# A change to a kernel

A Trainium2 kernel in Tile. Each change is traced through the code before it is run; then its result is given, and at the end why.

## The inputs

From the reference program:

~~~python
D_MODEL = 1024
BATCH = 1
SEQ = 256
DEPTH = 2
N_Q_HEADS = 8
N_KV_HEADS = 2
HEAD_DIM = 128
Q_GROUP = N_Q_HEADS // N_KV_HEADS
ATTN_WIDTH = N_Q_HEADS * HEAD_DIM
KV_WIDTH = N_KV_HEADS * HEAD_DIM
ROPE_AXIS_DIM = HEAD_DIM // 2
ROPE_THETA = 10000.0
GRID_W = 64
Q_BLOCK = 128
LRU_WIDTH = D_MODEL
LRU_BLOCKS = 8
LRU_BLOCK_W = LRU_WIDTH // LRU_BLOCKS
CONV_WIDTH = 4
CONV_PAD_LEFT = 2
CONV_PAD_RIGHT = 1
LRU_C = 8.0
N_BRANCHES = 2
IN_WIDTH = ATTN_WIDTH + 2 * KV_WIDTH + 2 * LRU_WIDTH + N_BRANCHES * D_MODEL
D_FF = 2816
N_EXPERTS = 8
TOP_K = 2
EXPERT_FF = 3584
N_DENSE = (DEPTH + 1) // 2
N_MOE = DEPTH // 2
N_MOD = 6
NORM_EPS = 1e-6
kernel_name = "hybrid_rglru_gqa_axialrope_moe_encoder"
~~~

The reference program's inputs, by name, type and shape:

~~~text
x: float32 [1, 256, 1024]
c: float32 [1, 1024]
w_mod: float32 [2, 1024, 6144]
b_mod: float32 [2, 6144]
w_in: float32 [2, 1024, 5632]
q_norm_gain: float32 [2, 128]
k_norm_gain: float32 [2, 128]
conv_w: float32 [2, 4, 1024]
conv_b: float32 [2, 1024]
lru_w_a: float32 [2, 2, 8, 128, 128]
lru_b_a: float32 [2, 2, 1024]
lru_w_x: float32 [2, 2, 8, 128, 128]
lru_b_x: float32 [2, 2, 1024]
lru_lambda: float32 [2, 2, 1024]
w_o_attn: float32 [2, 1024, 1024]
w_o_lru: float32 [2, 1024, 1024]
w_out: float32 [2, 1024, 1024]
ffn_w_gate: float32 [1, 1024, 2816]
ffn_w_up: float32 [1, 1024, 2816]
ffn_w_down: float32 [1, 2816, 1024]
router_w: float32 [1, 1024, 8]
router_b: float32 [1, 8]
moe_w_gate: float32 [1, 8, 1024, 3584]
moe_w_up: float32 [1, 8, 1024, 3584]
moe_w_down: float32 [1, 8, 3584, 1024]
final_gain: float32 [1024]
~~~

## The kernel

This version passes the check below. Parts that the changes do not touch are left out, as marked.

~~~python
import contextlib
import numpy as np
import concourse.bass as bass
import concourse.tile as tile
from concourse import mybir
from concourse.bass import ds
F32 = mybir.dt.float32
F32R = mybir.dt.float32r
I32 = mybir.dt.int32
U32 = mybir.dt.uint32
AF = mybir.ActivationFunctionType
OP = mybir.AluOpType
AX = mybir.AxisListType
T = 256
D = 1024
ND = D // 128
IN_W = 5632
D_FF = 2816
NE = 8
E_FF = 3584
EPS = 1e-6
GRID_W = 64
_CW, _CB, _BA, _BX, _LAM, _BM = 0, 32, 40, 56, 72, 88
_LV = 136
_VC = 2 * _LV
_VR = _VC + 8
NV = _VR + 64
_ID, _IOTA = 0, 128
NC_ = 256
def trunk(tc, a, out, dbg=None):
    nc = tc.nc
    ctx = contextlib.ExitStack()
    cst = ctx.enter_context(tc.tile_pool(name="cst", bufs=1))
    wts = ctx.enter_context(tc.tile_pool(name="wts", bufs=1))
    act = ctx.enter_context(tc.tile_pool(name="act", bufs=1))
    psp = ctx.enter_context(tc.tile_pool(name="psp", bufs=1, space=bass.MemoryType.PSUM))
    ctx.enter_context(tc.manual_schedule())
    V, S, PE, G = nc.vector, nc.scalar, nc.tensor, nc.gpsimd
    def place3(dt):
        return wts.tile([128, 2048], dt, name="raw3", tag="raw3", bufs=1)
    raws = [place3(F32) if i == 3 else wts.tile([128, 2048], F32, name=f"raw{i}") for i in range(7)]
    wls = [wts.tile([128, 2048], F32R, name=f"wl{i}") for i in range(2)]
    SLOTS = {"rawa": raws[:3], "lru": raws[4:6], "mod": raws[5:], "mod1": raws[6:], "first": raws[1:],
             "wh": [wts.tile([128, 2048], F32R, name=f"wh{i}") for i in range(3)],
             "wl": wls}
    turn = {n: 0 for n in [*SLOTS, "wla", "raw"]}
    def slot(n):
        turn[n] += 1
        return SLOTS[n][(turn[n] - 1) % len(SLOTS[n])]
    BUFS = {"big": 7, "big2": 1, "t4k": 4, "t2k": 5, "t1k": 3, "cs": 2, "rsq": 2, "smq": 2}
    def buf(tag, shape, dt=F32, name=None):
        return act.tile(list(shape), dt, name=name or tag, tag=tag, bufs=BUFS.get(tag, 1))
    def big(name, dt=F32, shape=(128, ND, T)):
        return buf("big", shape, dt, name)
    def pm(name, shape):
        return psp.tile(shape, F32, name=name, tag="m", bufs=4)
    def pd(name, shape):
        return psp.tile(shape, F32, name=name, tag="d", bufs=4)
    def axpy(m, r, w):
        V.scalar_tensor_tensor(out=m, in0=r, scalar=w, in1=m, op0=OP.mult, op1=OP.add)
    def load(src, tag, q=None, halves=False):
        r = slot(tag)
        for c in ((slice(0, 1024), slice(1024, 2048)) if halves else (slice(0, 2048),)):
            (q or nc.sync).dma_start(out=r[:, c], in_=src[:, c])
        return r
    def split_act(hi, lo, src):
        S.copy(hi, src)
        V.tensor_tensor(out=lo, in0=src, in1=hi.bitcast(F32), op=OP.subtract)
    class Unit:
        pre = post = None
        halves = False
        keep = False
        mm_last = False
        def __init__(self, src, mm_hi, mm_lo, post=None):
            self.src, self.mm_hi, self.mm_lo, self.post = src, mm_hi, mm_lo, post
    ON_V, ON_G = [(V, 0, 2048)], [(G, 0, 2048)]
    BOTH = [(V, 0, 1408), (G, 1408, 2048)]
    HALVES = [(V, 0, 704), (G, 704, 1024), (V, 1024, 1728), (G, 1728, 2048)]
    class Run:
        def __init__(self, units, raw, wl, nxt=(), carry=((), {}, {}), engs=None, extra={}):
            self.units, self.tag, self.wl, self.nxt, self.engs, self.extra = units, raw, wl, nxt, engs or (ON_V,), extra
            self.la = len(SLOTS[wl]) - 1
            self.pe_at, self.ev_at, self.on = {}, {}, {}
            self.raw, self.hi, self.lo = list(carry[0]), dict(carry[1]), dict(carry[2])
            self.i = 0
        def total(self):
            return len(self.units) + len(self.nxt)
        def carry(self):
            n = len(self.units)
            return (self.raw[n:],) + tuple({j - n: v for j, v in d.items() if j >= n} for d in (self.hi, self.lo))
        def at(self, u, pe=None, ev=None):
            if pe:
                self.pe_at.setdefault(u, []).append(pe)
            if ev:
                self.ev_at.setdefault(u, []).append(ev)
        def defer(self, pe=None, ev=None, d=1):
            self.at(self.i + d, pe, ev)
        def place(self, j):
            return j - sum(x < j for x in self.extra)
        def ahead(self, i):
            n = len(self.raw)
            while n in self.extra or self.place(n) < self.place(i + self.la + 1) + len(SLOTS[self.tag]):
                n += 1
            return n
        def loads(self, upto):
            while len(self.raw) < min(upto, self.total()):
                j, n = len(self.raw), len(self.units)
                src = self.units[j].src if j < n else self.nxt[j - n]
                if j in self.extra:
                    nc.sync.dma_start(out=self.extra[j], in_=src)
                    self.raw.append(self.extra[j])
                else:
                    self.raw.append(load(src, self.tag, halves=self.halves(j)))
        def halves(self, j):
            return j < len(self.units) and self.units[j].halves
        def make_hi(self, j):
            if j < self.total() and j not in self.hi:
                self.hi[j] = slot("wh")
                for c in ((slice(0, 1024), slice(1024, 2048)) if self.halves(j) else (slice(0, 2048),)):
                    S.copy(self.hi[j][:, c], self.raw[j][:, c])
        def make_lo(self, j):
            if j < self.total() and j not in self.lo:
                self.lo[j] = slot(self.wl)
                for eng, c0, c1 in HALVES if self.halves(j) else self.on.get(j, self.engs[j % len(self.engs)]):
                    eng.tensor_tensor(out=self.lo[j][:, c0:c1], in0=self.raw[j][:, c0:c1],
                                      in1=self.hi[j][:, c0:c1].bitcast(F32), op=OP.subtract)
        def start(self):
            self.loads(len(SLOTS[self.tag]))
            for j in range(self.la + 1):
                self.make_hi(j)
            for j in range(self.la):
                self.make_lo(j)
        def go(self, upto=None):
            upto = len(self.units) if upto is None else upto
            while self.i < upto:
                i = self.i
                u = self.units[i]
                if i and self.units[i - 1].post:
                    self.units[i - 1].post()
                if u.pre:
# ... lines 141 to 144 left out
                self.make_lo(i + self.la)
                self.loads(self.ahead(i))
                u.mm_hi(self.hi[i])
                if not u.keep:
                    self.make_hi(i + self.la + 1)
                for f in self.pe_at.pop(i, []):
                    f()
                u.mm_lo(self.lo[i])
                if not u.mm_last:
                    self.make_hi(i + self.la + 1)
                for f in self.ev_at.pop(i, []):
                    f()
                self.i += 1
            if upto == len(self.units) and self.units[-1].post:
                self.units[-1].post()
    vec = cst.tile([128, NV], F32, name="vec")
    nc.sync.dma_start(out=vec, in_=a["vecs"])
    xT = act.tile([128, ND, T], F32, name="xT", tag="xT", bufs=1)
    con = cst.tile([128, NC_], F32, name="con")
    ones = cst.tile([128, 128], F32, name="ones")
    V.memset(ones, 1.0)
    eps = cst.tile([128, 1], F32, name="eps")
# ... lines 167 to 169 left out
    cact = cst.tile([128, 8], F32, name="cact")
    modc = [cst.tile([128, 48], F32, name=f"modc{l}") for l in range(2)]
    g2row = cst.tile([128, D], F32, name="g2row")
    class Mod:
        def __init__(self, l, i, row=False, bank=pd):
            self.l, self.i, self.row, self.bank = l, i, row, bank
            self.r = [None, None]
        def load1(self, hv, q=None, tag="mod"):
            self.r[hv] = load(a["w_mod"][self.l, self.i, hv], tag, q)
        def acc(self, k):
            r = self.r[k // 4][:, (k % 4) * 512:(k % 4 + 1) * 512]
            if k == 0:
                self.m = buf("macc", [128, 512])
                G.tensor_tensor(out=self.m, in0=r, in1=cact[:, 0:1].to_broadcast([128, 512]), op=OP.mult)
            elif k < 4:
                G.tensor_tensor(out=r, in0=r, in1=cact[:, k:k + 1].to_broadcast([128, 512]), op=OP.mult)
                G.tensor_tensor(out=self.m, in0=self.m, in1=r, op=OP.add)
            else:
                axpy(self.m, r, cact[:, k:k + 1])
        def half0(self):
            r = [self.r[0][:, k * 512:(k + 1) * 512] for k in range(4)]
            self.m = buf("t4k", [128, 512], name="macc1")
            V.tensor_scalar(self.m, r[0], cact[:, 0:1], None, op0=OP.mult)
            axpy(self.m, r[1], cact[:, 1:2])
            for k in (2, 3):
                S.activation(r[k], r[k], AF.Identity, scale=cact[:, k:k + 1])
            G.tensor_tensor(out=r[2], in0=r[2], in1=r[3], op=OP.add)
        def half1(self):
            V.tensor_tensor(out=self.m, in0=self.m, in1=self.r[0][:, 1024:1536], op=OP.add)
            r = [self.r[1][:, k * 512:(k + 1) * 512] for k in range(4)]
            S.activation(r[3], r[3], AF.Identity, scale=cact[:, 7:8])
            for k in range(3):
                axpy(self.m, r[k], cact[:, 4 + k:5 + k])
            V.tensor_tensor(out=self.m, in0=self.m, in1=r[3], op=OP.add)
        def sums(self):
            if self.row:
                self.p = self.bank("modrow", [128, 512])
                PE.matmul(self.p, ones, self.m, start=True, stop=True)
                return
            self.p = self.bank("modp", [128, 4])
            for j in range(4):
                PE.matmul(self.p[:, j:j + 1], self.m[:, j * 128:(j + 1) * 128], ones[:, 0:1], start=True, stop=True)
        def done(self):
            l, i, p = self.l, self.i, self.p
            if self.row:
                h = (i - 10) * 512
                V.tensor_tensor(out=g2row[:, h:h + 512], in0=p, in1=g2row[:, h:h + 512], op=OP.add)
                return
            c = modc[l][:, 4 * i:4 * i + 4]
            b = vec[:, l * _LV + _BM + 4 * i:l * _LV + _BM + 4 * i + 4]
            part = i // 2
            V.scalar_tensor_tensor(out=c, in0=p, scalar=1.0 if part in (1, 4) else 0.0, in1=b, op0=OP.add, op1=OP.add)
            if part == 2:
                V.tensor_scalar(c, c, 0.5, None, op0=OP.mult)
    def mod_task(run, u0, m, n, tag="mod", late=0):
        run.at(u0 - 1, ev=lambda: m.load1(0, G, tag))
        if tag != "mod1":
            run.at(u0 - 1, ev=lambda: m.load1(1, G, tag))
        for k in range(4):
            run.at(u0, ev=lambda k=k: m.acc(k))
        if tag == "mod1":
            run.at(u0 - 1 + n // 2, ev=lambda: m.load1(1, G, tag))
        for k in range(4, 8):
            run.at(u0 + n - 1, ev=lambda k=k: m.acc(k))
        run.at(u0 + n + late, pe=m.sums, ev=m.done)
    def modcol(l, part, f):
        return modc[l][:, part * 8 + f:part * 8 + f + 1]
# ... lines 237 to 253 left out
    class Norm:
        def __init__(self, bank=pd, rw=None):
            self.p, self.bank, self.rw = None, bank, rw
        def square(self, f):
            sq = buf("t1k", [128, T], name="sq")
            S.activation(sq, xT[:, f, :], AF.Square)
            return sq
        def sums(self, f, sq, n=ND):
            if self.p is None:
                self.p = self.bank("ssq", [128, 9, 2])
            kw = dict(stop=(f == n - 1), skip_group_check=True)
            for t in range(2):
                PE.matmul(self.p[:, 8, t:t + 1], sq[:, t * 128:(t + 1) * 128], ones[:, 0:1],
                          start=(f == 0 and t == 0), **kw)
                if self.rw:
                    PE.matmul(self.p[:, 0:8, t], xT[:, f, t * 128:(t + 1) * 128], self.rw()[:, f, :], start=False, **kw)
        def table(self):
            d = buf("sqt", [128, 1])
            S.activation(d, eps, AF.Sqrt)
        def root(self, p=None):
            p = self.p[:, 8, :] if p is None else p
            self.rs = y = buf("rsy", [128, 2])
            m, u = buf("rqm", [128, 2]), buf("rqu", [128, 2])
            S.activation(y, p, AF.Sqrt, scale=1.0 / D, bias=eps)
            V.tensor_scalar(m, p, 1.0 / D, EPS, op0=OP.mult, op1=OP.add)
            V.reciprocal(y, y)
            V.tensor_tensor(out=u, in0=y, in1=y, op=OP.mult)
            V.scalar_tensor_tensor(out=u, in0=u, scalar=-0.5, in1=m, op0=OP.mult, op1=OP.mult)
            V.scalar_tensor_tensor(out=y, in0=u, scalar=1.5, in1=y, op0=OP.add, op1=OP.mult)
        def scale(self, bank):
            self.root()
            dg = buf("t1k", [128, 2, 128], name="dg")
            V.tensor_tensor(out=dg, in0=ident[:, None, :].to_broadcast([128, 2, 128]),
                            in1=self.rs[:, :, None].to_broadcast([128, 2, 128]), op=OP.mult)
            self.rb = bank("rb", [128, T])
            PE.matmul(self.rb, ones, dg.rearrange("p t n -> p (t n)"), start=True, stop=True)
        def split(self, l, sh, sc):
            self.hh, self.hl = big("hh", F32R), big("hl", F32R)
            self.part(l, sh, sc, range(ND))()
            return self.hh, self.hl
        def part(self, l, sh, sc, fs, late=4, room=None):
            prev = []
            def low():
                f, h = prev.pop(0)
                V.scalar_tensor_tensor(out=self.hl[:, f, :], in0=h, scalar=modcol(l, sh, f),
                                       in1=self.hh[:, f, :].bitcast(F32), op0=OP.add, op1=OP.subtract)
            def lows():
                while prev:
                    low()
            for f in fs:
# ... lines 304 to 307 left out
                prev.append((f, h))
                if len(prev) == late:
                    low()
            return lows
    def unit_T(src, x, use, last=False, new=False):
        st = {}
        kw = dict(skip_group_check=True)
        def part(fs, w, parts, first):
            w = w.rearrange("p (k f) -> p k f", k=ND)
            for k in range(ND):
                for f in fs:
                    for v, xv in enumerate(parts):
                        PE.matmul(st["p"][f][:, 0, :], w[:, k, f * 128:(f + 1) * 128], xv[:, k, :],
                                  start=(f == fs[0] and k == 0 and v == 0 and first), stop=(not first and k == ND - 1), **kw)
        def mm_hi(w):
            st["w"] = w
            if last:
                st["p"] = [pm("gt", [128, 1, T]), pm("gt", [128, 1, T])]
            else:
                p = pm("gt", [128, 2, T])
                st["p"] = [p[:, 0:1, :], p[:, 1:2, :]]
                st["all"] = p
            xh, xl = x()
            part((0,) if last else (0, 1), w, (xh,) if new else (xh, xl), True)
        def mm_lo(w):
            xh, xl = x()
            if last:
                part((0,), w, (xh,), False)
                use(st["p"][0], 0)
                part((1,), st["w"], (xh, xl), True)
                part((1,), w, (xh,), False)
                use(st["p"][1], 1)
                return
            part((0, 1), w, (xh,), False)
            if new:
                part((0, 1), st["w"], (xl,), False)
        un = Unit(src, mm_hi, mm_lo, None if last else lambda: use(st["all"]))
        un.keep, un.mm_last = last or new, last
        return un
    def units_tok(src, x, use):
        st = {}
        def half(hv):
            def go(w, parts, first, last):
                for kk in range(4):
                    for t in range(2):
                        for v, xv in enumerate(parts):
                            PE.matmul(st["p"][t], xv[:, 4 * hv + kk, t * 128:(t + 1) * 128], w[:, kk * 512:(kk + 1) * 512],
                                      start=(first and kk == 0 and v == 0), stop=(last and kk == 3))
            def mm_hi(w):
                if hv == 0:
                    st["p"] = [pm("gk", [128, 512]) for _ in range(2)]
                go(w, x(), hv == 0, False)
            def mm_lo(w):
                go(w, x()[:1], False, hv == 1)
            return Unit(src[hv], mm_hi, mm_lo, (lambda: use(st["p"])) if hv else None)
        return [half(0), half(1)]
    MIX = 34
    def mixer(l, nrm, run, U):
        vb = l * _LV
        M = {}
        w_T, w_tok = a["w_in_T"][l], a["w_in_tok"][l]
        units = run.units
        def h():
            return M["hh"], M["hl"]
# ... lines 372 to 425 left out
        def lru(hf, u_load, u_gate, u_root, u_scan):
            n0 = 4 * hf
            K = {}
            def fetch():
                K["w"] = load(a["lru_w"][l, hf], "lru").rearrange("p (g e n j) -> p g e n j", g=2, e=2, n=4)
            def gate_pe(e, j):
                def go():
                    p = K["p", e, j] = pd("gate", [128, 2, T])
                    for g in range(2):
                        PE.matmul(p[:, g, :], K["w"][:, g, e, j, :], M["xc"][:, n0 + j, :], start=True, stop=True)
                return go
            def gate_ev(e, j):
# ... lines 438 to 454 left out
            def root():
                for e in range(2):
                    tr, ti, la = K[e]
                    S.activation(tr, tr, AF.Sqrt)
                    V.scalar_tensor_tensor(out=tr, in0=la, scalar=1.0, in1=tr, op0=OP.add, op1=OP.mult)
            def scan(e):
                def go():
                    tr, ti, la = K[e]
                    if hf == 0 and e == 0:
                        M["hs"] = big("hs")
                    hs = M["hs"][:, n0:n0 + 4, :]
# ... lines 466 to 478 left out
            for s in range(8):
                e, j = divmod(s, 4)
                run.at(u_gate(s), pe=gate_pe(e, j), ev=gate_ev(e, j))
            run.at(u_root, ev=root)
            for e in range(2):
# ... lines 484 to 502 left out
        def use_kv(p):
# ... lines 504 to 513 left out
            for t in range(2):
                G.tensor_tensor(out=os[t], in0=os[t], in1=rk[:, 2 * t:2 * t + 2][:, :, None].to_broadcast([128, 2, 128]), op=OP.mult)
            def pe():
                M["kp"] = pd("kTp", [128, 2, T])
                for t in range(2):
                    for g in range(2):
                        PE.transpose(M["kp"][:, g, t * 128:(t + 1) * 128], os[t][:, g, :], ident)
            run.defer(pe, lambda: S.copy(M["kT"], M["kp"]), d=2)
        def use_q(c):
            def use(p):
# ... lines 524 to 526 left out
                def one(t):
                    o = rope(p[t], 4, 0, t, sq[:, t, :])
                    P = {}
                    def pe():
                        P["p"] = pd("qTp", [128, 4, 128])
                        for j in range(4):
                            PE.transpose(P["p"][:, j, :], o[:, j, :], ident)
                    def ev():
                        S.copy(M["qT"][:, 4 * c:4 * c + 4, t * 128:(t + 1) * 128], P["p"])
                        if t == 1:
                            r = M["rq", c] = buf("rsq", [128, 8])
                            rsqrt(r, sq.rearrange("p t h -> p (t h)"), 1.0 / 128, G, "rp")
                            G.tensor_scalar(r, r, 128.0 ** -0.5, None, op0=OP.mult)
                    run.defer(pe, ev, d=2)
                one(0)
                run.defer(ev=lambda: one(1))
            return use
        def heads(h0, u):
            g, c = h0 // 4, h0 // 4
            H = {}
            hs = (0, 1)
            def scores():
                for n in hs:
                    H["s", n] = pd("score", [128, 2, T])
                    for t in range(2):
                        PE.matmul(H["s", n][:, t, :], M["qT"][:, h0 + n, t * 128:(t + 1) * 128], M["kT"][:, g, :],
                                  start=True, stop=True)
            def softmax():
                sc = buf("sc", [128, 3, 2, 2])
# ... lines 556 to 569 left out
            def turn_pe():
                for n in hs:
                    H["t", n] = pm("prT", [128, 2, T])
                    for t in range(2):
                        for k in range(2):
                            PE.transpose(H["t", n][:, k, t * 128:(t + 1) * 128],
                                         H["p", n][:, t, k * 128:(k + 1) * 128], ident)
            def turn_ev():
                for n in hs:
                    H["pT", n] = buf("t2k", [128, 2, T], name="pT")
                    S.copy(H["pT", n], H["t", n])
            def values_pe():
                H["y"] = pd("yat", [128, 2, T])
                for n in hs:
                    for k in range(2):
                        PE.matmul(H["y"][:, n, :], M["vt"][:, k, g * 128:(g + 1) * 128], H["pT", n][:, k, :],
                                  start=(k == 0), stop=(k == 1))
            def values_ev():
                if h0 == 0:
                    M["ah"], M["al"] = big("ah", F32R), buf("big2", [128, ND, T], F32R, "al")
                split_act(M["ah"][:, h0:h0 + 2, :], M["al"][:, h0:h0 + 2, :], H["y"])
# ... lines 591 to 593 left out
        def use_gate(n, b):
            def use(p):
                if b == 0:
                    M[n] = big(n)
                S.activation(M[n][:, 2 * b:2 * b + 2, :], p, AF.Tanh, scale=0.5)
            return use
        def use_xg(b):
            def use(p):
                if b == 0:
                    M["yh"], M["yl"] = big("yh", F32R), big("yl", F32R)
                fs = slice(2 * b, 2 * b + 2)
                ge = buf("t2k", [128, 2, T], name="ge")
                S.activation(ge, p, AF.Gelu_apprx_tanh)
                V.tensor_tensor(out=ge, in0=ge, in1=M["hs"][:, fs, :], op=OP.mult)
                split_act(M["yh"][:, fs, :], M["yl"][:, fs, :], ge)
            return use
        def use_olru(b):
            def use(p):
                g = M["gl"][:, 2 * b:2 * b + 2, :]
                V.scalar_tensor_tensor(out=g, in0=g, scalar=1.0, in1=p, op0=OP.add, op1=OP.mult)
            return use
        def use_oattn(b):
            def use(p):
                if b == 0:
                    M["mh"], M["ml"] = big("mh", F32R), big("ml", F32R)
                fs = slice(2 * b, 2 * b + 2)
                g = M["ga"][:, fs, :]
                V.scalar_tensor_tensor(out=g, in0=g, scalar=1.0, in1=p, op0=OP.add, op1=OP.mult)
                V.tensor_tensor(out=g, in0=g, in1=M["gl"][:, fs, :], op=OP.add)
                split_act(M["mh"][:, fs, :], M["ml"][:, fs, :], g)
            return use
        n2 = Norm(rw=(lambda: R["rw"]) if l else None)
        def use_out(b):
            sq = [None, None]
            def one(p, j):
                f = 2 * b + j
                V.scalar_tensor_tensor(out=xT[:, f, :], in0=p, scalar=modcol(l, 2, f),
                                       in1=xT[:, f, :], op0=OP.mult, op1=OP.add)
                sq[j] = n2.square(f)
            def pe():
                for j in range(2):
                    n2.sums(2 * b + j, sq[j])
            def use(p):
                one(p[:, 0, :], 0)
                one(p[:, 1, :], 1)
                run.defer(pe, d=0)
            def use_last(p, j):
                one(p[:, 0, :], j)
                if j:
                    pe()
            return use if b < 3 else use_last
        first = len(units)
# ... lines 646 to 650 left out
        units += [unit_T(w_T[4 + b], h, use_xg(b)) for b in range(4)]
        units += [unit_T(w_T[8 + b], h, use_gate("ga", b)) for b in range(4)]
        units += [unit_T(a["w_o_lru"][l, b], lambda: (M["yh"], M["yl"]), use_olru(b)) for b in range(4)]
        units += [unit_T(a["w_o_attn"][l, b], lambda: (M["ah"], M["al"]), use_oattn(b)) for b in range(4)]
        units += [unit_T(a["w_out"][l, b], lambda: (M["mh"], M["ml"]), use_out(b), last=(b == 3)) for b in range(4)]
        assert len(units) == first + MIX and first == U
        def pre():
            if l:
                nrm.scale(pd)
                nrm.split(1, 0, 1)
            M["hh"], M["hl"] = nrm.hh, nrm.hl
        units[U].pre = pre
# ... lines 663 to 669 left out
        if l:
# ... lines 671 to 673 left out
            run.at(U + 32, ev=begin)
            run.at(U + 33, pe=begin2)
        lru(0, U, lambda s: U + 3 + s * 5 // 8, U + 8, (U + 9, U + 9))
        lru(1, U + 1, lambda s: U + 7 + s * 5 // 8, U + 12, (U + 13, U + 13))
        for h_ in range(0, 8, 2):
            heads(h_, U + 20 + h_ // 2)
        return n2
    FFN = 33
    def ffn(nrm, run, U):
        M = {}
        NB = D_FF // 256
        units = run.units
        n1 = Norm(pm)
        def h():
            return M["hh"], M["hl"]
        def use_gate(b):
            def use(p):
                M["g", b] = p
            return use
        def use_up(b):
            def use(p):
                sg = buf("t2k", [128, 2, T], name="sg")
                Ah, Al = (buf("t2k", [128, 2, T], F32R, "A" + v) for v in "hl")
                S.activation(sg, M["g", b], AF.Silu)
                V.tensor_tensor(out=sg, in0=sg, in1=p, op=OP.mult)
                split_act(Ah, Al, sg)
                M["A", b] = Ah, Al
            return use
        def unit_down(b):
            st = {}
            last = b == NB - 1
            def go(v, w, i, dt):
                PE.matmul(M["dac"][dt // 2][:, dt % 2, :], w[:, i * D + dt * 128:i * D + (dt + 1) * 128],
                          M["A", b][v][:, i, :], start=(v == 0 and not st.get("lo") and b == 0 and i == 0 and dt % 2 == 0),
                          stop=(last and i == 1 and bool(st.get("lo"))), skip_group_check=True)
            def mm_hi(w):
                if b == 0:
                    M["dac"] = [pd("dacc", [128, 2, T]) for _ in range(4)]
                st["w"] = w
                if not last:
                    for v in range(2):
                        for i in range(2):
                            for dt in range(ND):
                                go(v, w, i, dt)
            def mm_lo(w):
                if last:
                    for dt in range(ND):
                        st["lo"] = False
                        for i in range(2):
                            for v in range(2):
                                go(v, st["w"], i, dt)
                        st["lo"] = True
                        for i in range(2):
                            go(0, w, i, dt)
# ... lines 728 to 732 left out
                    return
                st["lo"] = True
                for i in range(2):
                    for dt in range(ND):
                        go(0, w, i, dt)
            def out(f):
                V.scalar_tensor_tensor(out=xT[:, f, :], in0=M["dac"][f // 2][:, f % 2, :], scalar=modcol(0, 5, f),
                                       in1=xT[:, f, :], op0=OP.mult, op1=OP.add)
                st["sq"] = st.get("sq", []) + [(f, n1.square(f))]
                if f > 2:
                    n1.sums(*st["sq"].pop(0))
            un = Unit(a["ffn_w_down"][b], mm_hi, mm_lo)
            un.keep = un.mm_last = last
            return un
        first = len(units)
# ... lines 748 to 752 left out
        units.append(unit_down(NB - 1))
        assert len(units) == first + FFN and first == U
        def pre():
            nrm.scale(pd)
            M["hh"], M["hl"] = nrm.split(0, 3, 4)
        units[U].pre = pre
        run.at(U + FFN - 1, pe=n1.table)
        run.on[U + FFN + 1] = ON_G
        return n1
    NF = E_FF // 512
    SRC = [[a[n][e, k] for n in ("moe_w_gate", "moe_w_up") for k in range(2)] +
# ... lines 764 to 766 left out
    R = {}
    def router_dve():
        rw = vec[:, _VR:_VR + 64].rearrange("p (k e) -> p k e", k=ND)
        t = buf("t1k", [128, 8, 8], name="rwt")
        c = buf("rwc", [128, 8])
        V.tensor_tensor(out=t.rearrange("p e k -> p k e"), in0=rw,
                        in1=modc[1][:, 24:32][:, :, None].to_broadcast([128, 8, 8]), op=OP.mult)
        V.tensor_reduce(out=c, in_=t, axis=AX.X, op=OP.add)
        V.tensor_tensor(out=rw, in0=rw, in1=modc[1][:, 32:40][:, :, None].to_broadcast([128, 8, 8]), op=OP.mult)
        R["rw"] = rw
        R["c"] = c
    def router_pe():
        R["p"] = pd("rbias", [128, 8])
        PE.matmul(R["p"], ones, R["c"], start=True, stop=True)
    def router_ev():
        R["b"] = buf("rb", [128, 8])
        V.tensor_tensor(out=R["b"], in0=R["p"], in1=rbrow, op=OP.add)
    def begin0():
        tri = buf("t1k", [128, 128], name="tri")
        nc.sync.dma_start(out=tri, in_=a["tri"])
        R["tri"] = buf("t2k", [128, 272], F32R, name="trir")
        G.tensor_copy(R["tri"][:, 0:128], tri)
        G.tensor_copy(R["tri"][:, 128:256], ones)
        R["first"].loads(3)
    def begin():
        first = R["first"]
        SLOTS["raw"][6] = place3(F32)
        SLOTS["wlm"] = [wls[0], big("wlg", F32R, (128, 2048)), wls[1]]
        turn["wlm"] = 0
        first.wl, first.engs = "wlm", (BOTH,)
        first.make_hi(0)
        first.loads(7)
        first.make_hi(1)
    def begin2():
        first = R["first"]
        first.make_lo(0)
        first.make_lo(1)
        first.loads(9)
        R["rows"] = {(t, 0): to_rows(t, 0) for t in range(2)}
    def to_rows(t, q):
        p = pm("rows", [128, 4, 128])
        for j in range(4):
            PE.transpose(p[:, j, :], xT[:, 4 * q + j, t * 128:(t + 1) * 128], ident)
        return p.rearrange("p a b -> p (a b)")
    def moe(nrm):
# ... lines 812 to 818 left out
        first.on[2] = ON_G
# ... lines 820 to 832 left out
        def f1(t):
            V.scalar_tensor_tensor(out=lg[:, t, :], in0=nrm.p[:, 0:8, t], scalar=nrm.rs[:, t:t + 1], in1=R["b"],
                                   op0=OP.mult, op1=OP.add)
        def f2(t):
            V.max(out=mx[:, t, :], in_=lg[:, t, :])
        def f3(t):
            V.max_index(out=ix[:, t, :], in_max=mx[:, t, :], in_values=lg[:, t, :])
        def f4(t):
            V.tensor_copy(fx[:, t, :], ix[:, t, :])
        def f5(t):
            V.tensor_scalar(sel[:, t, :], iota[:, 0:8], fx[:, t, 0:1], None, op0=OP.is_equal)
            V.tensor_scalar(m1[:, t, :], iota[:, 0:8], fx[:, t, 1:2], None, op0=OP.is_equal)
        tmr = R["tri"][:, 256:272].rearrange("p (t e) -> p t e", t=2)
        def f6(t):
            V.tensor_tensor(out=tmr[:, t, :], in0=sel[:, t, :], in1=m1[:, t, :], op=OP.add)
# ... lines 848 to 850 left out
        pp = pd("posp", [128, 3, 8])
        PE.matmul(pp[:, 0, :], tri, tmr[:, 0, :], start=True, stop=True)
        PE.matmul(pp[:, 1, :], all1, tmr[:, 0, :], start=True, stop=False)
        PE.matmul(pp[:, 1, :], tri, tmr[:, 1, :], start=False, stop=True)
        PE.matmul(pp[:, 2, :], all1, tmr[:, 0, :], start=True, stop=False)
        PE.matmul(pp[:, 2, :], all1, tmr[:, 1, :], start=False, stop=True)
        V.tensor_tensor(out=pw[:, :, 1:2], in0=mx[:, :, 1:2], in1=mx[:, :, 0:1], op=OP.subtract)
        S.activation(pw[:, :, 1:2], pw[:, :, 1:2], AF.Exp)
# ... lines 859 to 864 left out
        def weights():
            V.tensor_scalar(pw[:, :, 0:1], pw[:, :, 1:2], 1.0, None, op0=OP.add)
            V.reciprocal(pw[:, :, 0:1], pw[:, :, 0:1])
            V.tensor_tensor(out=pw[:, :, 1:2], in0=pw[:, :, 1:2], in1=pw[:, :, 0:1], op=OP.mult)
            for t in range(2):
                V.tensor_scalar(cw[:, t, :], sel[:, t, :], pw[:, t, 0:1], None, op0=OP.mult)
                V.scalar_tensor_tensor(out=cw[:, t, :], in0=m1[:, t, :], scalar=pw[:, t, 1:2], in1=cw[:, t, :],
                                       op0=OP.mult, op1=OP.add)
        def select(o, e, off):
            for t in range(2):
                V.tensor_scalar(o[:, t, :], iota, float(off), pos[:, t, e:e + 1], op0=OP.add, op1=OP.is_equal)
        def gather(oh, xg, xp, q, banks=2):
# ... lines 877 to 886 left out
            def ev():
                m = buf("t2k", [128, 4, 128], name="gm")[:, :, 0:n]
                hi = xg[:, 0, qs, :] if xg is not None else xp[:, qs, 0:64]
                lo = xg[:, 1, qs, :] if xg is not None else xp[:, qs, 64:128]
                w = [(modcol(1, 4, 4 * q + j), modcol(1, 3, 4 * q + j)) for j in range(4)]
                for j in range(4):
                    S.activation(hi[:, j, :], p[j], AF.Identity, scale=w[j][0], bias=w[j][1])
                    i = j ^ (2 if banks == 2 else 0)
                    V.tensor_scalar(m[:, i, :], p[i], w[i][0], w[i][1], op0=OP.mult, op1=OP.add)
                V.tensor_tensor(out=lo, in0=m, in1=hi.bitcast(F32), op=OP.subtract)
                if xg is not None and xp is not None:
                    S.copy(xp[:, qs, 0:64], hi[:, :, 0:64].bitcast(F32))
                    V.tensor_copy(xp[:, qs, 64:128], lo[:, :, 0:64].bitcast(F32))
            return ev
        def back(oh, e, packed):
# ... lines 902 to 906 left out
            K = {}
            def pe():
                K["pt"] = pm("ohT", [128, 3, 128])
                for t in range(2):
                    PE.transpose(K["pt"][:, t, :], ohf[:, t, :], ident)
                for t in range(2):
                    PE.matmul(K["pt"][:, 2, 0:1], ohf[:, t, :], cw[:, t, e:e + 1], start=(t == 0), stop=(t == 1))
            def ev():
                K["ohT"] = buf("t1k", [128, 2, 128], F32R, "ohT")
                S.copy(K["ohT"], K["pt"][:, 0:2, :])
                K["cs"] = buf("cs", [128, 1])
                V.tensor_copy(K["cs"], K["pt"][:, 2, 0:1])
            return K, pe, ev
        def expert(e, blocks, ahead, carry):
            nb = len(blocks)
            Y = [[None, None] for _ in blocks]
            E = {}
            def mmb(o, x, k, packed, w, last, start, stop):
                if packed:
                    PE.matmul(o, x[:, k, :], w, start=start and not last, stop=stop and last)
                elif last:
                    PE.matmul(o, x[:, 0, k, :], w, start=False, stop=stop)
                else:
                    PE.matmul(o, x[:, 0, k, :], w, start=start, stop=False)
                    PE.matmul(o, x[:, 1, k, :], w, start=False, stop=False)
            def unit_in(s, m, hv):
                def go(w, last):
                    if hv == 0 and not last:
                        E[s, m] = [pm("egu", [128, 512]) for _ in blocks]
                    for bi, (oh, xg, packed) in enumerate(blocks):
                        for kk in range(4):
                            k = 4 * hv + kk
                            mmb(E[s, m][bi], xg, k, packed, w[:, kk * 512:(kk + 1) * 512], last, k == 0, k == ND - 1)
                return Unit(None, lambda w: go(w, False), lambda w: go(w, True), (lambda: silu(s)) if m and hv else None)
            def silu(s):
                As = []
                for bi, (oh, xg, packed) in enumerate(blocks):
                    pg, pu = E[s, 0][bi], E[s, 1][bi]
                    A = buf("t2k", [128, 512], name="A")
# ... lines 946 to 956 left out
                P = {}
                def pe():
                    for bi, (oh, xg, packed) in enumerate(blocks):
                        n = 64 if packed else 128
                        P[bi] = pm("aT", [128, 4, n])
                        for j in range(4):
                            PE.transpose(P[bi][:, j, :], As[bi][0:n, j * 128:(j + 1) * 128], ident[0:n, 0:n])
                def ev():
                    out = []
                    for bi, (oh, xg, packed) in enumerate(blocks):
                        if packed:
                            Ah = buf("t4k", [128, 4, 2, 64], F32R, "Ap4")
                            split_act(Ah[:, :, 0], Ah[:, :, 1], P[bi])
                            out.append(Ah.rearrange("p j v s -> p j (v s)"))
                        else:
                            Ah = buf("t4k", [128, 2, 4, 128], F32R, "Ah4")
                            split_act(Ah[:, 0], Ah[:, 1], P[bi])
                            out.append(Ah)
                    E["A", s] = out
                run.defer(pe, ev, d=2 if nb == 1 and (late or s < NF - 1) else 1)
            def unit_down(s, c):
                end = s == NF - 1
                def part(w, last):
                    for bi, (oh, xg, packed) in enumerate(blocks):
                        for j in range(4):
                            mmb(Y[bi][c], E["A", s][bi], j, packed, w[:, j * 512:(j + 1) * 512], last,
                                s == 0 and j == 0, end and j == 3)
                def mm_hi(w):
                    if s == 0:
                        for bi in range(nb):
                            Y[bi][c] = pd("Y", [128, 512])
                    part(w, False)
                def mm_lo(w):
                    part(w, True)
                    if end:
                        rows(c)
                un = Unit(None, mm_hi, mm_lo)
                un.keep = un.mm_last = end and c
                return un
            final = e == NE - 1
            def rows(c):
                cc = slice(c * 512, (c + 1) * 512)
                for bi in range(nb):
                    K = bk[bi]
                    yh, yl = K["y", c] = [buf("t2k", [128, 512], F32R, "Y" + v) for v in "hl"]
                    if final:
                        ys = buf("t2k", [128, 512], name="Ys")
                        V.scalar_tensor_tensor(out=ys, in0=Y[bi][c], scalar=K["cs"], in1=g2row[:, cc], op0=OP.mult, op1=OP.mult)
                        split_act(yh, yl, ys)
                    else:
                        S.activation(yh, Y[bi][c], AF.Identity, scale=K["cs"])
                        V.scalar_tensor_tensor(out=yl, in0=Y[bi][c], scalar=K["cs"], in1=yh.bitcast(F32),
                                               op0=OP.mult, op1=OP.subtract)
            sc = {}
            def scatter_pe(c):
                for t in range(2):
                    p = sc[t] = pm("sct", [128, 512])
                    for v in range(2):
                        for bi in range(nb):
                            PE.matmul(p, bk[bi]["ohT"][:, t, :], bk[bi]["y", c][v],
                                      start=(v == 0 and bi == 0), stop=(v == 1 and bi == nb - 1))
            def scatter_ev(c):
                cc = slice(c * 512, (c + 1) * 512)
                for t in range(2):
                    if e:
                        V.tensor_tensor(out=acc[:, t, cc], in0=acc[:, t, cc], in1=sc[t], op=OP.add)
                    else:
                        V.tensor_copy(acc[:, t, cc], sc[t])
                    if final:
                        finish(t, c)
            late = final and nb == 1
            units = []
            def step_in(s):
                for n, w in enumerate(("moe_w_gate", "moe_w_up")):
                    for hv in range(2):
                        units.append(unit_in(s, n, hv))
                        units[-1].src = a[w][e, 2 * s + hv]
            def step_down(s):
                for c in range(2):
                    units.append(unit_down(s, c))
                    units[-1].src = a["moe_w_down"][e, s, c]
            for s in range(NF):
                step_in(s)
                if s and not (late and s >= NF - 2):
                    step_down(s - 1)
            for s in range(NF - 3 if late else NF - 1, NF):
                step_down(s)
            run = Run(units, "raw", "wlm", SRC[e + 1] if e + 1 < NE else (), carry, (BOTH,), {} if e else R["extra"])
            if final:
                units[-1].halves = True
                if late:
                    units[-4].keep = units[-4].mm_last = True
            dpos = [8 + 6 * s for s in range(NF - 1)]
            bk = []
            def backs():
                for oh, xg, packed in blocks:
                    K, pe, ev = back(oh, e, packed)
                    bk.append(K)
                    run.defer(pe, ev)
            if ahead:
                run.at(dpos[0], ev=ahead[0])
                if len(ahead) > 2:
                    run.at(dpos[2], ev=ahead[2])
                for n, f in enumerate(ahead[1]):
                    E["ga", n] = None
                    def pe(n=n, f=f):
                        E["ga", n] = f()
                    run.at(dpos[(1, 2, 3, 4)[n]] + 1, pe, lambda n=n: E["ga", n]())
            run.at(dpos[3], ev=backs)
            if e == 0:
                def rows_of(t):
                    p = {}
                    def pe():
                        for q in range(2):
                            p[q] = to_rows(t, q)
                    def ev():
                        for q in range(2):
                            S.copy(xr[:, t, q * 512:(q + 1) * 512], p[q])
                    run.at(dpos[4 + t] + 1, pe, ev)
                rows_of(0)
                rows_of(1)
            if final:
                run.at(8, ev=lambda: nc.sync.dma_start(out=fgrow, in_=a["final_gain"][None, :].partition_broadcast(128)))
                for t in range(2):
                    run.at(8 + 6 * t, ev=lambda t=t: G.tensor_tensor(out=acc[:, t, :], in0=acc[:, t, :], in1=g2row, op=OP.mult))
                    run.at(11 + 6 * t, ev=lambda t=t: G.tensor_tensor(out=acc[:, t, :], in0=acc[:, t, :], in1=xr[:, t, :], op=OP.add))
                run.at(len(units) - 2, ev=lambda: S.activation(buf("sqt", [128, 1]), eps, AF.Sqrt))
            run.at(len(units) - 1, ev=lambda: (scatter_pe(0), scatter_ev(0)))
            run.go()
            scatter_pe(1)
            scatter_ev(1)
            return run.carry()
        fs = buf("fs", [128, 2, 2])
        fgrow = th[:, 0, :]
        def finish(t, c):
            cc = slice(c * 512, (c + 1) * 512)
            S.activation(buf("t2k", [128, 512], name="fsq"), acc[:, t, cc], AF.Square, accum_out=fs[:, t, c:c + 1])
            if c == 0:
                G.tensor_tensor(out=acc[:, t, cc], in0=acc[:, t, cc], in1=fgrow[:, cc], op=OP.mult)
        def new_xg():
            return act.tile([128, 2, ND, 128], F32R, name="xg", tag="big", bufs=BUFS["big"])
        ohs = buf("macc", [128, 2, 2, 128], F32R, "ohs")
        oh, xg = ohs[:, 0], new_xg()
        select(oh, 0, 0)
        cnt = nc.values_load_multi_w_load_instructions(ci[0:1, :], min_val=0, max_val=T)[1]
        for q in range(2):
            gather(oh, xg, xpair[:, 0], q, 2)()
        weights()
        carry = (first.raw, first.hi, first.lo)
        for e in range(NE):
            xp = xpair[:, e % 2]
            ahead = None
            if e + 1 < NE:
                on, xn = ohs[:, (e + 1) % 2], new_xg()
                G.memset(on[:, 0, 0:2].bitcast(F32), 0.0)
                G.memset(xn[:, 0, 0, 0:2].bitcast(F32), 0.0)
                ahead = [lambda: select(on, e + 1, 0),
                         [lambda q=q: gather(on, xn, xpair[:, (e + 1) % 2], q) for q in range(2)]]
                if e == 1:
                    x2s = act.tile([128, 2, ND, 128], F32R, name="x2s", tag="xT", bufs=1)
                    for i in range(2):
                        G.memset(x2s[:, i, 0, 0:2].bitcast(F32), 0.0)
                if e:
                    K = {}
                    def select2():
                        K["o"] = buf("t1k", [128, 2, 128], F32R, "oh2")
                        select(K["o"], e + 1, 128)
                    ahead[1] += [lambda q=q: gather(K["o"], None, x2s[:, (e + 1) % 2], q) for q in range(2)]
                    ahead.append(select2)
            def more(packed):
                o2 = buf("t1k", [128, 2, 128], F32R, "oh2")
                select(o2, e, 128)
                if packed and e > 1:
                    return o2, x2s[:, e % 2], packed
                x2 = buf("t4k", [128, ND, 128], F32R, "xp2") if packed else buf("big2", [128, 2, ND, 128], F32R, "xg2")
                for q in range(2):
                    gather(o2, None if packed else x2, x2 if packed else None, q)()
                return o2, x2, packed
            t0 = dict(turn)
            def branch(blocks):
                turn.update(t0)
                return expert(e, blocks(), ahead, carry)
            with tc.If(cnt[e] > 128) as big_e:
                with tc.If(cnt[e] > 192) as huge_e:
                    branch(lambda: [(oh, xg, False), more(False)])
                with huge_e.Else():
                    branch(lambda: [(oh, xg, False), more(True)])
            with big_e.Else():
                with tc.If(cnt[e] > 64) as mid_e:
                    branch(lambda: [(oh, xg, False)])
                with mid_e.Else():
                    left = branch(lambda: [(oh, xp, True)])
            carry = left
            if e + 1 < NE:
# ... lines 1151 to 1167 left out
    run = Run([], "rawa", "wla")
# ... lines 1169 to 1172 left out
    MODS = ((6, 6, "mod1"), (12, 5, "mod1"), (18, 3, "mod"), (21, 3, "mod"), (25, 3, "mod"), (28, 3, "mod"))
# ... lines 1174 to 1177 left out
    for n, (l, i) in enumerate([(0, 10), (0, 11), (1, 0), (1, 1), (1, 2), (1, 3), (1, 4), (1, 5)]):
        mod_task(run, MIX + 1 + 4 * n - (n == 7), Mod(l, i, bank=pm), 3, late=1)
    for n, (u, k, tag) in enumerate(MODS):
        mod_task(run, MIX + FFN + u, Mod(1, 6 + n, row=(n >= 4)), k, tag)
    n1.hh, n1.hl = big("hh", F32R), big("hl", F32R)
    c0, c1, c2, c3 = (start[i] for i in (0, 2, 1, 3))
    def fetch(m):
        for hv in range(2):
            m.load1(hv, tag="first")
# ... lines 1187 to 1215 left out
    run.engs = (ON_G,)
    run.make_lo(0)
    run.engs = (ON_V,)
# ... lines 1219 to 1228 left out
    rbrow = cst.tile([128, 8], F32, name="rbrow")
# ... lines 1230 to 1240 left out
_PLAIN = ["b_mod", "q_norm_gain", "k_norm_gain", "router_b", "final_gain"]
def _by_cols(w):
    b = w.shape[:-2]
    w = w.reshape(b + (ND, 128, w.shape[-1] // 256, 256))
    return np.ascontiguousarray(np.moveaxis(w, -2, -4).swapaxes(-3, -2)).reshape(b + (-1, 128, 2048))
def _by_depth(w):
    b = w.shape[:-2]
    w = w.reshape(b + (2, 4, 128, w.shape[-1] // 512, 512))
    return np.ascontiguousarray(np.moveaxis(w, -2, -5).swapaxes(-3, -2)).reshape(b + (-1, 2, 128, 2048))
def _by_depth_n(w):
    b = w.shape[:-2]
    w = w.reshape(b + (-1, 4, 128, 2, 512))
    return np.ascontiguousarray(np.moveaxis(w, -2, -4).swapaxes(-3, -2)).reshape(b + (-1, 2, 128, 2048))
def _by_rows(w):
    b = w.shape[:-2]
    w = w.reshape(b + (w.shape[-2] // 256, 2, 128, D))
    return np.ascontiguousarray(w.swapaxes(-3, -2)).reshape(b + (-1, 128, 2048))
def _cols(v):
    v = np.asarray(v)
    return np.ascontiguousarray(v.reshape(-1, ND, 128).transpose(2, 0, 1).reshape(128, -1))
# ... lines 1261 to 1297 left out
def kernel(**inputs):
    import concourse.bacc as bacc
    from concourse.bass_utils import run_bass_kernel_spmd
    arrays = _layout(inputs)
    nc = bacc.Bacc("TRN2", target_bir_lowering=False, num_devices=1)
    aps = {n: nc.dram_tensor(f"in_{n}_dram", v.shape, mybir.dt.from_np(v.dtype), kind="ExternalInput").ap()
           for n, v in arrays.items()}
    out = nc.dram_tensor("out_0_dram", (1, T, D), F32, kind="ExternalOutput").ap()
    with tile.TileContext(nc) as tc:
        trunk(tc, aps, out)
    r = run_bass_kernel_spmd(nc, [{f"in_{n}_dram": v for n, v in arrays.items()}], core_ids=[0])
    return r.results[0]["out_0_dram"]
~~~

## The check

Each version is built for the chip and then run in the instruction-level simulator with its race detector on. The run must end, and the outputs must be finite and agree with the reference within bounds. A version can fail by a data race, a semaphore race, a deadlock, NaN or inf, wrong values, a read of memory that it has not written, or a refusal by the build. The simulator fills memory that was never written with NaN and refuses most reads of bytes that still belong to an earlier tile. Tile gives a tile its slot at its first write; tiles of one tag take their slots in the order in which the code first writes them, while other ready work may be reordered; a deadlock over slots is found when the kernel is built.

## Change 1, to the kernel above

~~~diff
--- before.py
+++ after.py
@@ -1024,7 +1024,7 @@
                         V.tensor_copy(acc[:, t, cc], sc[t])
                     if final:
                         finish(t, c)
-            late = final and nb == 1
+            late = nb == 1
             units = []
             def step_in(s):
                 for n, w in enumerate(("moe_w_gate", "moe_w_up")):
@@ -1044,8 +1044,8 @@
             run = Run(units, "raw", "wlm", SRC[e + 1] if e + 1 < NE else (), carry, (BOTH,), {} if e else R["extra"])
             if final:
                 units[-1].halves = True
-                if late:
-                    units[-4].keep = units[-4].mm_last = True
+            if late:
+                pass
             dpos = [8 + 6 * s for s in range(NF - 1)]
             bk = []
             def backs():
@@ -1061,7 +1061,7 @@
                     E["ga", n] = None
                     def pe(n=n, f=f):
                         E["ga", n] = f()
-                    run.at(dpos[(1, 2, 3, 4)[n]] + 1, pe, lambda n=n: E["ga", n]())
+                    run.at((15, 21, 27, 37)[n], pe, lambda n=n: E["ga", n]())
             run.at(dpos[3], ev=backs)
             if e == 0:
                 def rows_of(t):
~~~

### Trace

1. The hunks, in order.
 - Hunk 1: `late = nb == 1`. It alters the unit order of every one-block branch, and `silu`'s defer distance. It touches tag "t4k" (`E["A", s]`) and PSUM tag "m".
 - Hunk 2: `units[-4].keep = units[-4].mm_last = True` becomes `pass`. It touches when slot "wh" is rewritten for the last expert.
 - Hunk 3: the ahead gathers' units go from `dpos[(1, 2, 3, 4)[n]] + 1` to `(15, 21, 27, 37)[n]`. It touches PSUM in every branch, two-block branches included.

2. Hunk 1, order. NF = 3584/512 = 7, so there are 7·4 + 7·2 = 42 units.
 - Plain order: in0 0-3, in1 4-7, d0 8-9, in2 10-13, d1 14-15, and so on to in5 28-31, d4 32-33, in6 34-37, d5 38-39, d6 40-41.
 - Late order: the same up to in5 28-31, then in6 32-35, d4 36-37, d5 38-39, d6 40-41.
 - Is any down step lost or doubled? s = 1..4 issues d0..d3, and `range(NF - 3 ...)` issues d4..d6. Each appears once.
 - The first units, which `SRC[e + 1]` prefetches, do not move. Load counts match across branches, so `turn` agrees.

3. Hunk 1, operands ready in time? `silu(6)` is the post of unit 35 and runs at i = 36. With d=2 its transposes and `E["A", 6]` come at 38, and the first reader is unit 40. A5 is made at 34 and read at 38. Live at once are A4, A5 and A6, three of the four "t4k" buffers; other users of that tag in unseen lines cannot be counted. Nothing printed breaks.

4. Hunk 1, e = 0: `rows_of(0)` runs at dpos[4]+1 = 33, now inside in6. It needs two "m" tiles while E[6,0] holds one bank. E[5,0] and E[5,1] were read by `silu(5)` at the start of 32, so 1 + 2 fits in 4.

5. Hunk 2: unit 38 is d5 c0. `la` = 3 − 1 = 2, so `make_hi(41)` rewrites the "wh" slot of hi[38] (three slots), now directly after `u.mm_hi(self.hi[38])`. Does `mm_lo(38)` still read hi? `part(w, True)` takes `w = self.lo[38]` only. The copy is ordered behind mm_hi's matmuls by Tile's tracking. Losing the flags costs no correctness.

6. Hunk 3: n = 0, 1, 2 give dpos[1]+1 = 15, dpos[2]+1 = 21 and dpos[3]+1 = 27, unchanged. Only n = 3 moves, from 33 to 37. That entry exists when `if e:` extends `ahead[1]` to four gathers, so for e = 1..6. In a late branch unit 37 is d4 c1: E[6] was drained at 36 and `aT` comes at 38, so banks are free.

7. The same line in a two-block branch: `late` is False there, so the plain order holds and 37 is in6's last unit (m = 1, hv = 1). What holds PSUM then?
 - `psp` has only tags "m" and "d", four buffers each; with 8 banks per partition, as the Trainium skill's PSUM page gives, that is all of PSUM.
 - Unit 34: `E[s, m] = [pm("egu", ...) for _ in blocks]` takes 2 "m" banks.
 - Unit 36 takes 2 more, so all 4 "m" are held. Their reader is `silu(6)`, posted after unit 37.
 - `Y[bi][c] = pd("Y", ...)` was taken at d0 for 2 blocks × 2 columns, so all 4 "d" are held until `rows(c)` at units 40-41.

8. Can the gather start anyway? In `go`, unit 37 runs `u.mm_hi(...)`, then `for f in self.pe_at.pop(i, [])`, then `u.mm_lo(...)`. The gather's matmuls therefore come between the two. `gather`'s own allocations are in left-out lines, but `ev` reads `p[j]` as matmul outputs, and either tag is full. The gather's first write waits for a slot. An "m" slot frees only after `silu(6)`, which needs `mm_lo(37)`'s final matmuls (`stop` at k = ND − 1). Those stand behind the gather on TensorE.

9. Could that order be relaxed? `tc.manual_schedule()` is in force, and the Trainium skill's TensorE page keeps MATMULs in program order, pulling only LDWEIGHTS ahead. "d" slots free later still, behind the same queue. The wait closes on itself: gather → slot → silu(6) → mm_lo(37) → gather.

10. Does the old place escape? At 33 the plain order is in d4 c1. E[5] was drained at 32 and the `aT` tiles (d=1) are evacuated there without needing later PE work, so slots come free. The move into unit 37 is what creates the cycle.

11. Weighing: the reordering in hunk 1 and the dropped flags close. The gather at 37 in the `huge_e` and `big_e` two-block branches for e = 1..6 waits on a slot that cannot be freed. The branches are built whatever the routing counts, so the cycle should surface while the kernel is built. The forecast is a deadlock over PSUM slots.

Verdict before the run: it deadlocks (chance of passing: 4 in 100).

### Result

The version deadlocked.

~~~text
DeadlockException: Deadlock detected!
Tile gat_13247 (needed by I-13249, InstMatmult from kernel.py::884) is waiting for a slot of tag 'm' of pool 'psp' (bufs=4); all of that tag's slots are held by egu_13142, egu_13143, egu_13200, egu_13201.
If the tiles on a line above must be live at the same time, raise bufs= for their tag or give some of them another tag.
  line 1306, in kernel: with tile.TileContext(nc) as tc:
~~~

## Trying a fix

Steps 7 to 9 found it: `gat_13247` waits for tag 'm' of `psp`, whose `bufs=4` slots are the four `egu` tiles of a two-block `in6`. A repair can keep unit 37 for one-block branches and give two-block ones unit 33 again.

~~~diff
--- before.py
+++ after.py
@@ -1062,5 +1062,5 @@
                     def pe(n=n, f=f):
                         E["ga", n] = f()
-                    run.at((15, 21, 27, 37)[n], pe, lambda n=n: E["ga", n]())
+                    run.at((15, 21, 27, 37 if late else 33)[n], pe, lambda n=n: E["ga", n]())
             run.at(dpos[3], ev=backs)
             if e == 0:
~~~

Two-block branches regain the passing version's gather places. In one-block branches unit 37 is `d4`'s second half: `silu(6)` has read both `egu` tiles at 36, and `aT` comes at 38. The new risk is in those branches, where `oh2` keeps a "t1k" slot four units longer and three activations share "t4k", with unseen users of both tags. No printed line allocates "t1k" in that span, so a pass is likely. Chance of passing: 88 in 100.

The patched version passed the check.

The run confirms that unit 33 clears the slot cycle in two-block branches; nothing ran on a chip. The patch cures the fault and gives up only the two-block move to 37. No other printed place needs mending. The late order for e = 0..6, the dropped flags and the one-block move were run only together, so the pass does not test each of them alone. The forecast's "three activations share "t4k"" misleads: at most two are live, as A4's last read is in unit 37 and A6's first write in unit 38.

## Why change 1 failed

The rule that decides is Tile's, as the check states it: a tile takes its slot at its first write, and a deadlock over slots is found at the build. The order comes from `go`, which runs `pe_at` between `u.mm_hi` and `u.mm_lo`. Before the change, `dpos[4] + 1` kept the fourth gather at unit 33, where the `egu` tiles of in5 had already been read by `silu(5)`.

On a chip. The build stops while the instructions are being ordered, so no program exists and nothing reaches a chip.

The trace in hindsight. Steps 7 and 8 decided it, and the message confirms their count of four "egu" holders. It also settles which tag the gather needs, which step 8 left open. Step 8's reason, that `silu(6)` needs `mm_lo(37)`, holds for the two `m = 1` tiles only: the two `m = 0` tiles are complete after unit 35. What keeps those two held is that `silu(6)`, their reader, is written after unit 37 and so, in ScalarE's written order, after the gather's `ev`, whose `S.activation` needs the gather's matmuls; the lines of `silu` that read them are left out.

Step 3 is false in "Live at once are A4, A5 and A6". A4 is last read by `mm_lo` of unit 37, while A6 is first written in the `ev` of unit 38, so at most two of the four buffers hold activations at once.

Step 10 rests partly on left-out `gather` lines, since its tile count is not printed. The patched version, which builds with 33 in two-block branches, supports it. Step 9 leans on unprinted behaviour of `manual_schedule()`; the reported deadlock agrees with it. Step 1 is too wide in "every one-block branch": for the last expert `late` was already true there, so hunk 1 changes only the one-block branches of e = 0..6. Its "It touches PSUM in every branch" for hunk 3 is too wide as well: only the fourth gather moves, and it exists only for e = 1..6, as step 6 says. No second fault showed.

To carry over. When a deferred PSUM task moves to another unit index, check that unit in every branch's order, and count the tag's live tiles there against `bufs`, including tiles whose reader runs only after that unit.
